# A change to a kernel

A Trainium2 kernel in Tile. Each change is traced through the code before it is run; then its result is given, and at the end why.

## The inputs

From the reference program:

~~~python
D_MODEL = 1024
BATCH = 1
SEQ = 512
DEPTH = 2
GLA_HEADS = 4
GLA_DK = 64
GLA_DV = 128
GLA_GATE_RANK = 16
GLA_GATE_TEMP = 16.0
GLA_CHUNK = 64
NSA_HEADS = 8
NSA_KV_GROUPS = 2
NSA_HPG = NSA_HEADS // NSA_KV_GROUPS
NSA_DH = 64
NSA_CMP_BLOCK = 32
NSA_CMP_STRIDE = 16
NSA_CMP_HIDDEN = 128
NSA_SEL_BLOCK = 64
NSA_TOPN = 16
NSA_WINDOW = 512
NSA_QBLOCK = 128
NSA_BRANCHES = 3
SGU_WIDTH = 2 * D_MODEL
SGU_GROUPS = 8
SGU_CHUNK = 128
FFN_HIDDEN = 4 * D_MODEL
NORM_EPS = 1e-6
NEG_BIG = -1e30
POS_BIG = 1e30
EVEN_PROJ_SIZES = (GLA_HEADS * GLA_DK, GLA_HEADS * GLA_DK, GLA_HEADS * GLA_DV, GLA_GATE_RANK, GLA_HEADS * GLA_DV, NSA_HEADS * NSA_DH, NSA_KV_GROUPS * NSA_DH, NSA_KV_GROUPS * NSA_DH, NSA_KV_GROUPS * NSA_DH, NSA_KV_GROUPS * NSA_DH, NSA_KV_GROUPS * NSA_DH, NSA_KV_GROUPS * NSA_DH, NSA_HEADS * NSA_BRANCHES)
EVEN_PROJ_WIDTH = sum(EVEN_PROJ_SIZES)
EVEN_MIX_WIDTH = GLA_HEADS * GLA_DV + NSA_HEADS * NSA_DH
DEPTH_2 = 1
GRID_W = 64
HEAD_DIM = 64
def setup_inputs(seed=0):
    out = dict(first_inputs(seed))
    for name, value in second_inputs(seed + 1).items():
        if name != "x":
            out[name + "_2"] = value
    return out
def setup_inputs(seed=0):
    import zlib
    import numpy as np
    out = dict(_drawn_inputs(seed))
    spreads = {}
    factors = {'nsa_gate_b': 4.689,
     'o_ln_g': 3.8,
     'o_ln_b': 22.564,
     'ln0_b_2': 2.8,
     'b_in_2': 8.0,
     'na_rpb_2': 42.814,
     'swa_sink_2': 64.0,
     'b_out_2': 3.355,
     'ln1_b_2': 2.782,
     'b_ff1_2': 6.871,
     'b_ff2_2': 3.332,
     'ln2_b_2': 2.795}
    for name, (base, spread) in spreads.items():
        noise = np.random.default_rng([zlib.crc32(name.encode()), seed]).standard_normal(out[name].shape)
        drawn = base * np.exp(spread * noise) if base else spread * noise
        out[name] = jnp.asarray(drawn.astype(out[name].dtype))
    for name, factor in factors.items():
        out[name] = (out[name] * factor).astype(out[name].dtype)
    return out
~~~

## The kernel

This version passes the check below. Parts that the changes do not touch are left out, as marked.

~~~python
from contextlib import ExitStack
import numpy as np
import concourse.bass as bass
import concourse.tile as tile
from concourse import mybir
F32 = mybir.dt.float32
F32R = mybir.dt.float32r
BF16 = mybir.dt.bfloat16
I32 = mybir.dt.int32
AF = mybir.ActivationFunctionType
ALU = mybir.AluOpType
AX = mybir.AxisListType.X
PSUM = bass.MemoryType.PSUM
DRAM = bass.MemoryType.DRAM
T = 512
D = 1024
FF = 4096
EPS = 1e-6
LN_EPS = 1e-5
ALPHA = 2.0 ** 0.25
NEG = -1e30
P_BIN, P_BFF1, P_OLG, P_OLB, P_BGATE, P_NG, P_LN, P_END = 0, 34, 66, 82, 98, 100, 132, 164
C_ID, C_CM, C_CADD, C_CMUL, C_RST, C_GLM, C_NAW, C_SWM, C_PERM, C_COS, C_SIN, C_TRIL, C_END = (
    0, 128, 640, 768, 896, 1408, 1536, 1664, 2048, 2176, 2688, 3200, 3328)
def constants():
    c = np.zeros((128, C_END), np.float32)
    i = np.arange(128)
    c[:, C_ID:C_ID + 128] = np.eye(128)
    c[:, C_CM + 384:C_CM + 512] = np.where(i[None, :] <= i[:, None], 0.0, NEG)
    blk = np.arange(32)
    for n in range(4):
        ok = (16 * blk[None, :] + 31 <= (128 * n + i)[:, None]) & (blk[None, :] < 31)
        c[:, C_CADD + 32 * n:C_CADD + 32 * n + 32] = np.where(ok, 0.0, NEG)
        c[:, C_CMUL + 32 * n:C_CMUL + 32 * n + 32] = ok
    c[:, C_RST:C_RST + 512] = (np.arange(512) % 64 != 0)[None, :]
    same = (i[:, None] // 64) == (i[None, :] // 64)
    c[:, C_GLM:C_GLM + 128] = same & (i[:, None] <= i[None, :])
    col = (i // 64) * 8 + i % 8
    for b in range(4):
        cs = (0, 8, 24, 32)[b]
        lo = np.clip(16 * b + col - 8, 0, 48)
        key = cs + np.arange(32)
        ok = (key[None, :] >= lo[:, None]) & (key[None, :] < lo[:, None] + 16)
        c[:, C_NAW + 32 * b:C_NAW + 32 * b + 32] = np.where(ok, 0.0, NEG)
    kk = np.arange(384)
    c[:, C_SWM:C_SWM + 384] = np.where((kk[None, :] >= i[:, None]) & (kk[None, :] <= i[:, None] + 256), 0.0, NEG)
    f32 = np.float32
    inv = np.power(f32(500000.0), -np.arange(0, 16, 2, dtype=f32) / f32(16)).astype(f32)
    ang = np.arange(512, dtype=f32)[:, None] * inv[None, :]
    cos, sin = np.cos(ang).astype(f32).T, np.sin(ang).astype(f32).T
    c[:, C_COS:C_COS + 512] = 1.0
    for b in (0, 64):
        for d in range(8):
            c[b + d, C_PERM + b + d + 8] = 1.0
            c[b + d + 8, C_PERM + b + d] = 1.0
        c[b:b + 8, C_COS:C_COS + 512] = cos
        c[b + 8:b + 16, C_COS:C_COS + 512] = cos
        c[b:b + 8, C_SIN:C_SIN + 512] = -sin
        c[b + 8:b + 16, C_SIN:C_SIN + 512] = sin
    c[:, C_TRIL:C_TRIL + 128] = i[None, :] <= i[:, None]
    return c
class WeightStream:
    def __init__(self, nc, pool, specs, par, raw_bufs=2, bufs=3):
        self.nc, self.pool, self.specs, self.par = nc, pool, specs, par
# ... lines 65 to 70 stand in the diff
            _, k, w, pieces, _, _ = self.specs[i]
            r = self.pool.tile([128, k, w], F32, name="wraw", bufs=self.raw_bufs)
            for ps, ks, cs, src in pieces:
                self.nc.sync.dma_start(r[ps, ks, cs], src)
            self.raw[i] = r
            self.loaded += 1
    def start_split(self):
        i = self.started
# ... lines 79 to 84 stand in the diff
            wh = self.pool.tile([128, k, w], F32R, name="wh", bufs=self.bufs)
            wl = self.pool.tile([128, k, w], F32R, name="wl", bufs=self.bufs)
            self.live.append(i)
        else:
            return False
        self.split[i] = (wh, wl)
        n = max(1, 512 // w)
        for a in range(0, k, n):
            self.pending.append((i, a, min(n, k - a), perm, gain))
        self.started += 1
        return True
    def tick(self):
        if not self.pending and not self.start_split():
            return
        nc = self.nc
        i, a, n, perm, gain = self.pending.pop(0)
        wh, wl = self.split[i]
        r = self.raw[i]
        if gain is None:
            parts = [slice(a, a + n)]
        else:
            parts = [slice(k, k + 1) for k in range(a, a + n)]
        for p in parts:
            views = [(r[:, p, :], wh[:, p, :], wl[:, p, :])]
            if perm:
                views = []
                for g in range(2):
                    src = r[:, p.start, 256 * g:256 * g + 256].rearrange("p (i c) -> p i c", i=4)
                    views.append([src] + [t[:, p.start, :].rearrange("p (i g c) -> p g i c", g=2, i=4)[:, g]
                                          for t in (wh, wl)])
            for src, h, lo in views:
                if gain is None:
                    nc.scalar.activation(h, src, AF.Copy)
                    nc.vector.tensor_tensor(lo, src, h.bitcast(F32), op=ALU.subtract)
                else:
                    g = self.par[:, gain + p.start:gain + p.start + 1]
                    nc.scalar.activation(h, src, AF.Copy, scale=g)
                    nc.vector.scalar_tensor_tensor(lo, in0=src, scalar=g, in1=h.bitcast(F32), op0=ALU.mult,
                                                   op1=ALU.subtract)
# ... lines 124 to 129 stand in the diff
    def take(self, key, pair=False):
        i = self.pos
        assert self.specs[i][0] == key, (self.specs[i][0], key)
        self.live = [c for c in self.live if c >= i - pair]
        while self.started <= i or (self.pending and self.pending[0][0] <= i):
            n = len(self.pending)
            self.tick()
            assert self.pending or n, key
        self.pos += 1
        return self.split.pop(i)
A_ = slice(None)
def t_spec(key, w, c0, n=256, gain=None):
    return (key, 8, n, [(A_, A_, A_, w.rearrange("(k p) c -> p k c", p=128)[:, :, c0:c0 + n])], False, gain)
def n_spec(key, w, r0, c0, perm=False, gain=None):
    return (key, 4, 512, [(A_, A_, A_, w.rearrange("(k p) c -> p k c", p=128)[:, r0 // 128:r0 // 128 + 4, c0:c0 + 512])],
            perm, None if gain is None else gain + r0 // 128)
class Kernel:
    def __init__(self, tc, ins, out, cst, first=0, last=5):
        self.tc, self.nc, self.i, self.out, self.cst = tc, tc.nc, ins, out, cst
        self.first, self.last = first, last
        self.ctx = ExitStack()
        self.tail, self.hooks = [], []
    def build(self):
        tc, nc = self.tc, self.nc
        with self.ctx as ctx:
            self.fix = ctx.enter_context(tc.tile_pool(name="fix", bufs=1))
            self.wpool = ctx.enter_context(tc.tile_pool(name="wts", bufs=1))
            self.small = ctx.enter_context(tc.tile_pool(name="small", bufs=6))
            self.ps = ctx.enter_context(tc.tile_pool(name="ps", bufs=1, space=PSUM))
            self.dram = ctx.enter_context(tc.tile_pool(name="scratch", bufs=1, space=DRAM))
            ctx.enter_context(tc.manual_schedule())
            self.body()
    def bank(self, tag, shape, dt=F32):
        return self.ps.tile(shape, dt, name="ps_" + tag, bufs={"a": 4, "b": 2, "t": 2}[tag])
    def weight_specs(self):
        i, s = self.i, []
        w1, w2, e_in, e_out = i["ffn_w1"], i["ffn_w2"], i["e_w_in"][0], i["e_w_out"][0]
        def ffn(name, w1, w2, gain=None):
            for p in range(8):
                for c in range(2):
                    s.append(t_spec(f"{name}.{p}.u{c}", w1, 512 * p + 256 * c, gain=gain))
                for c in range(2):
                    s.append(n_spec(f"{name}.{p}.d{c}", w2, 512 * p, 512 * c))
        for ph in range(self.first, self.last + 1):
            if ph in (0, 2, 4):
                getattr(self, f"specs{ph}")(s)
            if ph in (1, 3):
                ffn(f"f{ph}", w1[ph // 2], w2[ph // 2], P_NG + 8 * ph)
            if ph == 5:
                ffn("f5", i["w_ff1_2"][0], i["w_ff2_2"][0])
        return s
    def body(self):
        nc, i = self.nc, self.i
        self.ident = self.fix.tile([128, 128], F32, name="ident")
        self.par = self.fix.tile([128, P_END], F32, name="par")
        self.eps = self.fix.tile([128, 4], F32, name="eps")
        self.junk = self.fix.tile([128, 1024], BF16, name="junk")
        self.h = self.fix.tile([128, 4, D], F32, name="h")
        self.xh = self.fix.tile([128, 8, T], F32R, name="xh")
        self.xl = self.fix.tile([128, 8, T], F32R, name="xl")
        self.W = WeightStream(nc, self.wpool, self.weight_specs(), self.par)
# ... lines 191 to 199 left out
        self.W.load_upto(1)
        load_x(1)
        self.W.load_upto(2)
        load_x(2)
        load_x(3)
        for c, v in enumerate((EPS, LN_EPS, 1.0, 0.0)):
            nc.vector.memset(self.eps[:, c:c + 1], v)
        p = self.bank("t", [128, 32])
        nc.tensor.transpose(p, ng, self.ident[0:32, 0:32])
        nc.vector.tensor_copy(self.par[:, P_NG:P_NG + 32], p)
        first, last = self.first, self.last
        pre = {0: "rms", 1: "rms", 2: "rms", 3: "rms", 4: "ln0", 5: "ln1"}
        self.load_params()
        self.start(pre[first])
        for ph in range(first, last + 1):
            nxt = pre[ph + 1] if ph < last else None
            getattr(self, f"phase{ph}")(nxt)
        assert self.W.pos == len(self.W.specs)
    def load_params(self):
        nc, i = self.nc, self.i
        r = self.praw
        b_in, rows = i["b_in_2"][0], lambda ap: ap.rearrange("(r c) -> r c", c=128)
        d = nc.gpsimd.dma_start
        d(r[98:100, :], rows(i["gla_b_gate"][0]))
        d(r[0:12, :], rows(b_in[0:1536]))
        qb = b_in[1536:2048].rearrange("(g i c) -> i g c", g=2, c=64)
        for g in range(2):
            d(r[12:16, 64 * g:64 * g + 64], qb[:, g, :])
        d(r[16:34, :], rows(b_in[2048:4352]))
        d(r[34:66, :], rows(i["b_ff1_2"][0]))
        d(r[66:82, :], rows(i["o_ln_g"][0]))
        d(r[82:98, :], rows(i["o_ln_b"][0]))
        for n, v in enumerate((i["ln0_g_2"], i["ln0_b_2"], i["ln1_g_2"][0], i["ln1_b_2"][0])):
            d(self.lnr[8 * n:8 * n + 8, :], rows(v))
    def params(self):
        p = self.bank("t", [128, P_NG])
        self.nc.tensor.transpose(p, self.praw[0:P_NG, :], self.ident[0:P_NG, 0:P_NG])
        self.nc.vector.tensor_copy(self.par[:, 0:P_NG], p)
        p = self.bank("t", [128, 32])
        self.nc.tensor.transpose(p, self.lnr, self.ident[0:32, 0:32])
        self.nc.vector.tensor_copy(self.par[:, P_LN:P_END], p)
    def bcast(self, pool, name, src, bufs=1):
        n = src.shape[0]
        t = pool.tile([128, n], F32, name=name, bufs=bufs)
        self.nc.gpsimd.dma_start(t, bass.AP(tensor=src.tensor, offset=src.offset, ap=[[0, 128], [1, n]]))
        return t
    def mm3(self, ps, sh, sl, mh, ml, start, stop):
        mm = self.nc.tensor.matmul
        mm(ps, sh, mh, start=start, stop=False)
        mm(ps, sh, ml, start=False, stop=False)
        mm(ps, sl, mh, start=False, stop=stop)
    def split(self, h, lo, src, scale=None, bias=None):
        nc = self.nc
        if scale is None:
            nc.scalar.activation(h, src, AF.Copy)
            nc.vector.tensor_tensor(lo, src, h.bitcast(F32), op=ALU.subtract)
        else:
            nc.scalar.activation(h, src, AF.Copy, scale=scale)
            nc.vector.scalar_tensor_tensor(lo, in0=src, scalar=scale, in1=h.bitcast(F32),
                                           op0=ALU.mult, op1=ALU.subtract)
    def t_step(self, ps, ch, cols, tsl=slice(0, T), k0=0):
        wh, wl = ch
        n = wh.shape[1]
        for k in range(n):
# ... lines 264 to 277 stand in the diff
            self.run_tail(1)
            for th in range(2):
                for m in range(4):
                    if th == 0:
                        if m % 2 == 0:
                            chs.append(self.W.take(keys[m // 2], pair=m == 2))
                        else:
                            self.run_tail(1)
                    self.t_step(banks[m], chs[m // 2], slice(128 * (m % 2), 128 * (m % 2) + 128),
                                slice(256 * th, 256 * th + 256))
                    if th == 1:
                        evac(m, banks[m])
                        yield m
            return
        m = 0
        for key in keys:
            ch = self.W.take(key)
            for c in range(ch[0].shape[2] // 128):
                b = self.bank("b", [128, T])
                self.t_step(b, ch, slice(128 * c, 128 * c + 128))
                evac(m, b)
                m += 1
                yield m
    def rstd(self, ss, scale, eps_col, name):
        nc, s = self.nc, self.small
        n = ss.shape[1]
        v = s.tile([128, n], F32, name="rs_v")
        y = s.tile([128, n], F32, name="rs_y")
        q = s.tile([128, n], F32, name="rs_q")
        r = s.tile([128, n], F32, name="rs_r")
        nc.scalar.activation(q, ss, AF.Sqrt, scale=scale, bias=self.eps[:, eps_col:eps_col + 1])
        nc.vector.tensor_scalar(v, ss, -0.5 * scale, -0.5 * (EPS, LN_EPS)[eps_col], op0=ALU.mult, op1=ALU.add)
        nc.vector.reciprocal(y, q)
        if n == 1:
            nc.vector.scalar_tensor_tensor(q, in0=y, scalar=y, in1=v, op0=ALU.mult, op1=ALU.mult)
        else:
            nc.vector.tensor_tensor(q, y, y, op=ALU.mult)
            nc.vector.tensor_tensor(q, q, v, op=ALU.mult)
        nc.vector.scalar_tensor_tensor(r, in0=q, scalar=1.5, in1=y, op0=ALU.add, op1=ALU.mult)
        return r
    def sumsq(self, src):
        ss = self.small.tile([128, 1], F32, name="ss")
        self.nc.scalar.activation(self.junk[:, :src.shape[-1]], src, AF.Square, accum_out=ss)
        return ss
    def ln_stats(self, src, n):
        nc, s = self.nc, self.small
        st = s.tile([128, 4, 6], F32, name="bn_s")
        mv = s.tile([128, 2], F32, name="bn_mv")
        for c in range(n // 512):
            nc.vector.bn_stats(st[:, c, :], src[:, 512 * c:512 * c + 512])
        nc.vector.bn_aggr(mv, st[:, :n // 512, :])
        return mv
    def transpose8(self, src, tb, scale=None):
        nc = self.nc
        tok = slice(128 * tb, 128 * tb + 128)
        for g in range(2):
            p = self.bank("t", [128, 4, 128])
            for c in range(4):
                k = 4 * g + c
                if scale is None:
                    nc.tensor.transpose(p[:, c, :], src[:, 128 * k:128 * k + 128], self.ident)
# ... lines 339 to 344 left out
            pass
        if kind == "rms":
            def b1():
                st["ss"] = self.sumsq(h)
            def b2():
                r = self.rstd(st["ss"], 1.0 / D, 0, "pre")
                st["d"] = self.small.tile([128, 128], F32, name="diag", bufs=2)
                nc.vector.tensor_scalar(st["d"], self.ident, r, None, op0=ALU.mult)
            return [b1, b2, lambda: self.transpose8(h, tb, st["d"])]
        if kind == "ln0":
            def b1():
                st["mv"] = self.ln_stats(h, D)
            def b2():
                self.ln_hat(h, h, st["mv"])
            return [b1, b2, lambda: self.transpose_ln(h, tb, P_LN, self.acc[:, tb, :])]
        return [nothing, nothing, lambda: self.transpose_ln(self.acc[:, tb, :], tb, P_LN + 16, self.h[:, tb, :])]
    def ln_hat(self, dst, src, mv):
        nc = self.nc
        r = self.rstd(mv[:, 1:2], 1.0, 1, "ln")
        m = self.small.tile([128, 1], F32, name="nmr")
        nc.vector.scalar_tensor_tensor(m, in0=mv[:, 0:1], scalar=-1.0, in1=r, op0=ALU.mult, op1=ALU.mult)
        nc.scalar.activation(dst, src, AF.Identity, scale=r, bias=m)
    def transpose_ln(self, src, tb, col, buf):
        nc = self.nc
        tok = slice(128 * tb, 128 * tb + 128)
        for g in range(2):
            p = self.bank("t", [128, 4, 128])
            t = buf[:, 512 * g:512 * g + 512].rearrange("p (c t) -> p c t", c=4)
            for c in range(4):
                k = 4 * g + c
                nc.tensor.transpose(p[:, c, :], src[:, 128 * k:128 * k + 128], self.ident)
            for c in range(4):
                k = col + 4 * g + c
                nc.scalar.activation(t[:, c, :], p[:, c, :], AF.Identity, scale=self.par[:, k:k + 1],
                                     bias=self.par[:, k + 8:k + 9])
            self.split(self.xh[:, 4 * g:4 * g + 4, tok], self.xl[:, 4 * g:4 * g + 4, tok], t)
    def start(self, kind):
        st = [self.pre_stages(kind, tb) for tb in range(4)]
        early = kind != "rms"
        if early:
            self.params()
            self.acc = self.fix.tile([128, 4, D], F32, name="acc")
        st[0][0]()
        st[0][1]()
        self.W.ahead(4)
        st[0][2]()
        st[1][0]()
        st[1][1]()
        self.tail = [lambda: (st[1][2](), st[2][0](), st[2][1]()), lambda: (st[2][2](), st[3][0](), st[3][1]()),
                     lambda: (st[3][2](), early or self.params())]
    def nat_mid(self, kh, kl, keys, acc, init):
        nc = self.nc
        def evac(tb, c, b):
            a = acc[:, tb, 512 * c:512 * c + 512]
            if init:
                nc.scalar.activation(a, b, AF.Copy)
            else:
                nc.vector.tensor_tensor(a, a, b, op=ALU.add)
        wh, wl = self.W.take(keys[0])
        banks = [self.bank("a", [128, 512]) for _ in range(4)]
        for k in range(4):
# ... lines 406 to 412 stand in the diff
        wh, wl = self.W.take(keys[1])
        for tb in range(4):
            tok = slice(128 * tb, 128 * tb + 128)
# ... lines 416 to 422 stand in the diff
        self.mm3(ps, sh, sl, mh, ml, start, stop)
    def nat_last(self, kh, kl, keys, acc, post, nxt):
        nc = self.nc
        c0, c1 = self.W.take(keys[0]), self.W.take(keys[1], pair=True)
        st = {}
        def run(tb, n):
            if 0 <= tb < 4 and n < len(st[tb]):
                st[tb][n]()
        for s in range(4):
            tok = slice(128 * s, 128 * s + 128)
            bs = [self.bank("a", [128, 512]) for _ in range(2)]
            for ks in ((0, 1, 2), (3,)):
                for c, ch in enumerate((c0, c1)):
                    for k in ks:
                        self.mm3(bs[c], kh[:, k, tok], kl[:, k, tok], ch[0][:, k, :], ch[1][:, k, :], k == 0, k == 3)
                    if len(ks) == 1:
                        self.W.tick()
                if len(ks) == 3:
                    run(s - 2, 5)
            st[s] = post(s) + (self.pre_stages(nxt, s) if nxt else [])
            for c in range(2):
                a = acc[:, s, 512 * c:512 * c + 512]
                nc.vector.tensor_tensor(a, a, bs[c], op=ALU.add)
            run(s, 0)
            run(s - 1, 4)
            run(s, 1)
            run(s, 2)
            run(s, 3)
        self.tail = [lambda: run(3, 4), lambda: run(2, 5), lambda: run(3, 5)]
    def run_tail(self, n=3):
        for _ in range(n):
            if self.tail:
                self.tail.pop(0)()
        if not self.tail:
            hooks, self.hooks = self.hooks, []
            for f in hooks:
                f()
    def after_tail(self, f):
        if self.tail:
            self.hooks.append(f)
        else:
            f()
    def rms_post(self, acc, g):
        def make(tb):
            nc, st = self.nc, {}
            a, h = acc[:, tb, :], self.h[:, tb, :]
            def a1():
                st["ss"] = self.sumsq(a)
            def a2():
                st["r"] = self.rstd(st["ss"], 1.0 / D, 0, "post")
            def b0():
                nc.vector.scalar_tensor_tensor(a, in0=a, scalar=st["r"], in1=g, op0=ALU.mult, op1=ALU.mult)
                nc.vector.tensor_tensor(h, h, a, op=ALU.add)
            return [a1, a2, b0]
        return make
    def dump(self):
        for tb in range(4):
            self.nc.sync.dma_start(self.out[0][128 * tb:128 * tb + 128, :], self.h[:, tb, :])
    def ffn(self, name, nxt, bias, prepare, acc_init):
        nc = self.nc
        got = []
        with self.tc.tile_pool(name="ffn", bufs=2) as pool:
            for c in range(2 if nxt else 0):
                self.W.place[f"{name}.7.d{c}"] = self.home(pool, f"last{c}")
# ... lines 487 to 543 left out
    def affine(self, t, after=None):
# ... lines 545 to 599 left out
    def phase0(self, nxt):
# ... lines 601 to 610 left out
        with self.tc.tile_pool(name="nsa", bufs=1) as pool:
# ... lines 612 to 614 left out
            self.nat_last(self.no[:, 0], self.no[:, 1], ["e.on0", "e.on1"], self.acc, self.rms_post(self.acc, got["g"]), nxt)
# ... lines 616 to 619 left out
    def gla(self, pool):
# ... lines 621 to 689 left out
        chs = [self.W.take("e.v0"), self.W.take("e.v1", pair=True)]
# ... lines 691 to 759 left out
        chs = [self.W.take("e.r0"), self.W.take("e.r1", pair=True)]
# ... lines 761 to 785 left out
        for kk in range(2):
            ch = self.W.take(f"e.nq{kk}")
# ... lines 788 to 797 left out
        for slot in range(n + max(skews)):
# ... lines 799 to 803 left out
                filler(slot)
    def nsa(self, pool):
        nc, i, att, cst = self.nc, self.i, self.att, self.cst
        self.no = pool.tile([128, 2, 4, T], F32R, name="no")
        w1 = pool.tile([128, 2, 16, 128], F32, name="cw1")
        self.W.place["e.on0"] = self.home(pool, "cw1")
        for n in range(2):
            nc.sync.dma_start(w1[:, n], i["nsa_cmp_w1"][0, n].rearrange("(l p) h -> p l h", p=128))
        cm = pool.tile([128, 512], F32, name="cm")
        cmask = pool.tile([128, 2, 4, 32], F32, name="cmask")
        nc.gpsimd.dma_start(cm, cst[:, C_CM:C_CM + 512])
        nc.gpsimd.dma_start(cmask.rearrange("p a b c -> p (a b c)"), cst[:, C_CADD:C_CADD + 256])
        w2 = pool.tile([128, 3, 64], F32, name="cw2")
        for n, src in enumerate((0, 0, 1)):
            nc.gpsimd.dma_start(w2[:, n, :], i["nsa_cmp_w2"][0, src])
        pos = pool.tile([32, 128], F32, name="pos")
        nc.gpsimd.dma_start(pos, i["nsa_cmp_pos"][0].rearrange("n (l q) d -> (n l) (q d)", q=2))
        post = pool.tile([128, 32], F32, name="post")
        kc2 = [pool.tile([128, 2, T], F32, name="P", bufs=3) for _ in range(2)]
        kcm = pool.tile([128, 32], F32, name="kcm")
        vbd = pool.tile([128, 2, 4, 64], F32, name="vbd")
        nc.gpsimd.memset(vbd, 0.0)
        g4 = pool.tile([128, 2, 4, 32], F32, name="g4")
        def evac_c(n, ps):
            lo, hi = slice(0, 64), slice(64, 128)
            k = kc2[n]
            nc.scalar.activation(k[lo, 0, :], ps[lo], AF.Copy)
            nc.scalar.activation(k[hi, 1, 0:511], ps[hi, 1:512], AF.Copy)
            nc.vector.tensor_copy(k[hi, 0, 0:511], ps[lo, 1:512])
            nc.vector.tensor_copy(k[lo, 1, :], ps[hi])
        for _ in self.t_phase(["e.c"], evac_c):
            pass
        p = self.bank("t", [128, 32])
        nc.tensor.transpose(p, pos, self.ident[0:32, 0:32])
        nc.vector.tensor_copy(post, p)
        def compress(n):
            p = self.bank("b", [128, 64])
            for lp in range(16):
                nc.tensor.matmul(p[:, 0:1], w1[:, n, lp, :], post[:, 16 * n + lp:16 * n + lp + 1],
                                 start=lp == 0, stop=lp == 15)
            hb = self.small.tile([128, 1], F32, name="hb")
            nc.vector.tensor_copy(hb, p[:, 0:1])
            p = self.bank("b", [128, 2, 31])
            for lp in range(16):
                nc.tensor.matmul(p, w1[:, n, lp, :], kc2[n][:, :, 2 * lp:2 * lp + 481:16], start=lp == 0, stop=lp == 15)
            g = pool.tile([128, 2, 32], F32, name="cg", bufs=2)
            nc.vector.memset(g, 0.0)
            nc.scalar.activation(g[:, :, 0:31], p, AF.Gelu_apprx_tanh, bias=hb)
            return g
        def k_cmp(g):
            p = self.bank("b", [128, 2, 32])
            nc.tensor.matmul(p, w2[:, 0:2, :].rearrange("p a b -> p (a b)"), g, start=True, stop=True)
            for hp in range(2):
                r = slice(64 * hp, 64 * hp + 64)
                nc.vector.tensor_copy(kcm[r, :], p[r, hp, :])
        def v_cmp(g):
            nc.vector.tensor_copy(g4, g[:, :, None, :].to_broadcast([128, 2, 4, 32]))
            p = self.bank("b", [128, 2, 64])
            for hp in range(2):
                nc.tensor.matmul(p[:, hp, :], g4[:, hp].rearrange("p a b -> p (a b)"), w2[:, 2, :], start=True, stop=True)
                for j in range(4):
# ... lines 865 to 870 stand in the diff
        def cmp_unit(n):
            tok = slice(128 * n, 128 * n + 128)
            d = {}
            def s1():
                ps = [self.bank("a", [128, 4, 32]) for _ in range(2)]
                for j in range(8):
                    r = slice(64 * (j // 4), 64 * (j // 4) + 64)
                    nc.tensor.matmul(ps[j // 4][:, j % 4, :], att[r, j % 4, tok], kcm[r, :], start=True, stop=True)
                s = pool.tile([128, 8, 32], F32, name="cs", bufs=2)
                m = self.small.tile([128, 8], F32, name="cmx")
                rs = self.small.tile([128, 8], F32, name="crs")
                b8 = [128, 8, 32]
                for g in range(2):
                    nc.vector.tensor_tensor(s[:, 4 * g:4 * g + 4, :], ps[g], cmask[:, 0, n, :][:, None, :].to_broadcast([128, 4, 32]),
                                            op=ALU.add)
                nc.vector.tensor_reduce(m, s, axis=AX, op=ALU.max)
                nc.vector.tensor_tensor(s, s, m[:, :, None].to_broadcast(b8), op=ALU.subtract)
                nc.scalar.activation(s, s, AF.Exp)
                nc.vector.tensor_tensor(s, s, cmask[:, 1, n, :][:, None, :].to_broadcast(b8), op=ALU.mult)
                nc.vector.tensor_reduce(rs, s, axis=AX, op=ALU.add)
                nc.vector.tensor_scalar(rs, rs, 1e-30, None, op0=ALU.max)
                nc.vector.reciprocal(rs, rs)
                nc.vector.tensor_tensor(rs, rs, self.gates[:, n, 0::3], op=ALU.mult)
                nc.vector.tensor_tensor(s, s, rs[:, :, None].to_broadcast(b8), op=ALU.mult)
                d["s"] = s
            def s2():
                p = self.bank("t", [128, 2, 128])
                for g in range(2):
                    nc.tensor.transpose(p[:, g, :], d["s"][:, 4 * g:4 * g + 4, :].rearrange("p a b -> p (a b)"), self.ident)
                pct[n] = pool.tile([128, 2, 128], F32, name="pct", bufs=2)
                nc.scalar.activation(pct[n], p, AF.Copy)
            return [s1, s2, None]
        oacc = {}
        def unit(n, q, br):
            tok, nk = slice(128 * n, 128 * n + 128), 128 * n + 128
            d = {}
            def s1():
                P = pool.tile([128, 2, T], F32, name="P", bufs=3)
                sm = self.small.tile([128, 2], F32, name="sm")
                D_ = pool.tile([128, 2, 128], F32, name="Dg", bufs=3)
                for hp in range(2):
                    r = slice(64 * hp, 64 * hp + 64)
                    s = self.bank("a", [128, T])
                    nc.tensor.matmul(s[:, :nk], att[r, q, tok], att[r, 3 + br, :nk], start=True, stop=True)
                    mx = self.small.tile([128, 1], F32, name="mx")
                    nc.vector.tensor_tensor_reduce(out=P[:, hp, :nk], in0=s[:, :nk], in1=cm[:, 512 - nk:], scale=-1.0,
                                                   scalar=3e38, op0=ALU.add, op1=ALU.min, accum_out=mx)
                    nc.scalar.activation(P[:, hp, :nk], P[:, hp, :nk], AF.Exp, scale=-1.0, bias=mx,
                                         accum_out=sm[:, hp:hp + 1])
                nc.vector.reciprocal(sm, sm)
                for hp in range(2):
                    gc = 3 * (q + 4 * hp) + br
                    nc.vector.tensor_scalar(D_[:, hp, :], self.ident, sm[:, hp:hp + 1], self.gates[:, n, gc:gc + 1],
                                            op0=ALU.mult, op1=ALU.mult)
                d["P"], d["D"] = P, D_
            def s2():
                PT = pool.tile([128, 2, 4, 128], F32, name="PT", bufs=2)
                for hp in range(2):
                    p = self.bank("t", [128, 4, 128])
                    for kb in range(n + 1):
                        nc.tensor.matmul(p[:, kb, :], d["P"][:, hp, 128 * kb:128 * kb + 128], d["D"][:, hp, :],
# ... lines 932 to 980 left out
    def phase4(self, nxt):
# ... lines 982 to 986 left out
        with self.tc.tile_pool(name="att2", bufs=1) as pool:
# ... lines 988 to 1054 left out
            for kk in range(2):
                ch = self.W.take(f"a.qb{kk}")
# ... lines 1057 to 1182 left out
        with self.tc.tile_pool(name="mix", bufs=1) as pool:
            self.W.place["a.o10"] = self.home(pool, "last")
# ... lines 1185 to 1187 left out
            for mp in range(4):
# ... lines 1189 to 1196 left out
                for which, key in ((0, f"a.ga{mp}"), (1, f"a.gb{mp}")):
                    for _ in self.t_phase([key], evac_g(which)):
                        pass
                wh, wl = self.W.take(f"a.br{mp}")
                for m in range(2):
                    cols = slice(128 * m, 128 * m + 128)
                    for which, o in ((0, no), (1, so)):
# ... lines 1204 to 1207 left out
                        self.W.tick()
# ... lines 1209 to 1239 left out
    def phase2(self, nxt):
        nc, i = self.nc, self.i
        got = {}
        with self.tc.tile_pool(name="sgu", bufs=1) as pool:
# ... lines 1244 to 1251 left out
            for c in range(2):
                self.W.place[f"s.o3{c}"] = home(c)
            wst = pool.tile([128, 8, 128], F32, name="wst")
            bsb = self.bcast(pool, "bsb", i["o_b_s"][0].rearrange("g t -> (g t)"))
            ones = pool.tile([128, 128], F32, name="ones")
            nc.vector.memset(ones, 1.0)
            def prepare():
                raw = self.fix.tile([128, 4, D], F32, name="acc")
                ws, tril = raw[:, 0, :].rearrange("p (g s) -> p g s", g=8), raw[:, 1, 0:128]
                nc.gpsimd.dma_start(ws, i["o_w_s"][0].rearrange("g t s -> t g s"))
                nc.gpsimd.dma_start(tril, self.cst[:, C_TRIL:C_TRIL + 128])
                nc.gpsimd.tensor_tensor(ws, ws, tril[:, None, :].to_broadcast([128, 8, 128]), op=ALU.mult)
                got["ws"] = ws
                got["g"] = self.bcast(self.fix, "g_post", i["norm_g"][1, 1])
            self.after_tail(prepare)
            st = self.small.tile([128, 4, 4, 6], F32, name="sgu_st", bufs=1)
            for c in range(4):
                chs = [self.W.take(f"s.v{c}0"), self.W.take(f"s.v{c}1", pair=True)]
                for tb in range(4):
                    b = self.bank("b", [128, 512])
                    self.n_step(b, chs, tb)
                    if c == 0:
                        self.run_tail(1)
                    dst = v[:, tb, 512 * c:512 * c + 512]
                    nc.scalar.activation(dst, b, AF.Gelu_apprx_tanh)
                    nc.vector.bn_stats(st[:, tb, c, :], dst)
                    if c == 1 and tb < 2:
                        p = self.bank("t", [128, 4, 128])
                        for g in range(4):
                            nc.tensor.transpose(p[:, g, :], got["ws"][:, 4 * tb + g, :], self.ident)
                        nc.scalar.activation(wst[:, 4 * tb:4 * tb + 4, :], p, AF.Copy)
            def norm_v():
                mv = self.small.tile([128, 4, 2], F32, name="sgu_mv", bufs=1)
                for tb in range(4):
                    nc.vector.bn_aggr(mv[:, tb, :], st[:, tb, :, :])
                r = self.rstd(mv[:, :, 1], 1.0, 0, "sgu")
                for tb in range(4):
                    nc.vector.tensor_scalar(v[:, tb, :], v[:, tb, :], mv[:, tb, 0:1], r[:, tb:tb + 1],
                                            op0=ALU.subtract, op1=ALU.mult)
            norm_v()
            acc = self.fix.tile([128, 4, D], F32, name="acc")
            for p in range(4):
                yh = pool.tile([128, 4, T], F32R, name="yh")
                yl = pool.tile([128, 4, T], F32R, name="yl")
                def evac(m, ps):
                    ct = 4 * p + m
                    g = ct // 2
                    u = pool.tile([128, T], F32, name="u", bufs=2)
                    nc.scalar.activation(u, ps, AF.Gelu_apprx_tanh)
                    mix = self.bank("a", [128, 4, 128])
                    rs = self.bank("t", [128, 128])
                    nc.tensor.matmul(rs, ones, wst[:, g, :], start=True, stop=True)
                    for tb in range(4):
                        nc.tensor.matmul(mix[:, tb, :], v[:, tb, 128 * ct:128 * ct + 128], wst[:, g, :],
                                         start=True, stop=True)
                    cc = pool.tile([128, 128], F32, name="cc", bufs=2)
                    nc.vector.scalar_tensor_tensor(cc, in0=rs, scalar=self.par[:, P_OLB + ct:P_OLB + ct + 1],
                                                   in1=bsb[:, 128 * g:128 * g + 128], op0=ALU.mult, op1=ALU.add)
                    y = pool.tile([128, 4, 128], F32, name="y")
                    nc.vector.scalar_tensor_tensor(y, in0=mix, scalar=self.par[:, P_OLG + ct:P_OLG + ct + 1],
                                                   in1=cc[:, None, :].to_broadcast([128, 4, 128]),
                                                   op0=ALU.mult, op1=ALU.add)
                    nc.vector.tensor_tensor(u, u, y.rearrange("p a b -> p (a b)"), op=ALU.mult)
# ... lines 1315 to 1320 stand in the diff
                        pass
                else:
                    self.nat_last(yh, yl, keys, acc, self.rms_post(acc, got["g"]), nxt)
                    if not nxt:
                        self.run_tail()
        if not nxt:
            self.dump()
_INS = ["x", "norm_g", "ffn_w1", "ffn_w2", "e_w_in", "e_w_out", "gla_w_gate", "gla_b_gate", "gla_norm",
        "nsa_gate_b", "nsa_cmp_pos", "nsa_cmp_w1", "nsa_cmp_w2", "o_w_in", "o_ln_g", "o_ln_b", "o_w_s",
        "o_b_s", "o_w_out", "ln0_g_2", "ln0_b_2", "w_in_2", "b_in_2", "na_rpb_2", "swa_sink_2",
        "w_branch_na_2", "w_branch_swa_2", "w_out_2", "b_out_2", "ln1_g_2", "ln1_b_2", "w_ff1_2",
        "b_ff1_2", "w_ff2_2", "b_ff2_2", "ln2_g_2", "ln2_b_2"]
_OUTS = [((1, 512, 1024), "float32")]
def kernel(**inputs):
    import concourse.bacc as _bacc
    import concourse.tile as _tile
    from concourse import mybir as _mybir
    from concourse.bass_utils import run_bass_kernel_spmd as _run
    nc = _bacc.Bacc("TRN2", target_bir_lowering=False, num_devices=1)
    arrays, aps = {}, {}
    given = {name: inputs[name] for name in _INS}
    given["consts"] = constants()
    for name, a in given.items():
        a = np.ascontiguousarray(a)
        arrays[f"in_{name}_dram"] = a
        aps[name] = nc.dram_tensor(f"in_{name}_dram", a.shape, _mybir.dt.from_np(a.dtype), kind="ExternalInput").ap()
    outs = []
    for n, (shape, dtype) in enumerate(_OUTS):
        dt = _mybir.dt.from_np(np.dtype(dtype))
        outs.append(nc.dram_tensor(f"out_{n}_dram", shape, dt, kind="ExternalOutput").ap())
    cst = aps.pop("consts")
    with _tile.TileContext(nc) as tc:
        Kernel(tc, aps, outs[0], cst).build()
    r = _run(nc, [arrays], core_ids=[0])
    got = tuple(r.results[0][f"out_{n}_dram"] for n in range(len(_OUTS)))
    return got[0]
~~~

## The check

Each version is built for the chip and then run in the instruction-level simulator with its race detector on. The run must end, and the outputs must be finite and agree with the reference within bounds. A version can fail by a data race, a semaphore race, a deadlock, NaN or inf, wrong values, a read of memory that it has not written, or a refusal by the build. The simulator fills memory that was never written with NaN and refuses most reads of bytes that still belong to an earlier tile. Tile gives a tile its slot at its first write; tiles of one tag take their slots in the order in which the code first writes them, while other ready work may be reordered; a deadlock over slots is found when the kernel is built.

## Change 1, to the kernel above

~~~diff
--- before.py
+++ after.py
@@ -65,6 +65,7 @@
         self.raw_bufs, self.bufs = raw_bufs, bufs
         self.loaded, self.pos, self.started, self.done = 0, 0, 0, 0
         self.raw, self.split, self.pending, self.place, self.live = {}, {}, [], {}, []
+        self.hold = {"e.on0", "s.o30", "s.o31"}
     def load_upto(self, n):
         while self.loaded < min(n, len(self.specs)):
             i = self.loaded
@@ -79,6 +80,8 @@
         if i >= min(self.loaded, len(self.specs)):
             return False
         key, k, w, _, perm, gain = self.specs[i]
+        if key in self.hold:
+            return False
         if key in self.place:
             wh, wl = self.place[key]()
         elif len(self.live) < self.bufs:
@@ -124,6 +127,10 @@
         if not self.pending:
             self.raw.pop(i)
             self.load_upto(i + 1 + self.raw_bufs)
+    def beat(self):
+        self.tick()
+        if self.started - (1 if self.pending else 0) - self.pos < 2:
+            self.tick()
     def ahead(self, n):
         for _ in range(n):
             self.tick()
@@ -264,14 +271,14 @@
             self.mm3(ps[:, tsl], wh[:, k, cols], wl[:, k, cols], self.xh[:, k0 + k, tsl], self.xl[:, k0 + k, tsl],
                      k0 + k == 0, k0 + k == 7)
             if k % 4 == 3:
-                self.W.tick()
+                self.W.beat()
     def n_step(self, ps, chs, tb):
         tok = slice(128 * tb, 128 * tb + 128)
         for k in range(8):
             wh, wl = chs[k // 4]
             self.mm3(ps, self.xh[:, k, tok], self.xl[:, k, tok], wh[:, k % 4, :], wl[:, k % 4, :], k == 0, k == 7)
             if k % 4 == 3:
-                self.W.tick()
+                self.W.beat()
     def t_phase(self, keys, evac, halves=False):
         if halves:
             chs, banks = [], [self.bank("a", [128, T]) for _ in range(4)]
@@ -406,7 +413,7 @@
             for tb in range(4):
                 tok = slice(128 * tb, 128 * tb + 128)
                 self.mm3_nat(banks[tb], kh[:, k, tok], kl[:, k, tok], wh[:, k, :], wl[:, k, :], k == 0, k == 3)
-            self.W.tick()
+            self.W.beat()
         for tb in range(4):
             evac(tb, 0, banks[tb])
         yield 0
@@ -416,7 +423,7 @@
             b = self.bank("a", [128, 512])
             for k in range(4):
                 self.mm3_nat(b, kh[:, k, tok], kl[:, k, tok], wh[:, k, :], wl[:, k, :], k == 0, k == 3)
-            self.W.tick()
+            self.W.beat()
             evac(tb, 1, b)
         yield 1
     def mm3_nat(self, ps, sh, sl, mh, ml, start, stop):
@@ -865,6 +872,7 @@
                     nc.vector.tensor_copy(vbd[32 * j:32 * j + 32, hp, j, :], p[32 * j:32 * j + 32, hp, :])
         gk = compress(0)
         gv = compress(1)
+        self.W.hold.discard("e.on0")
         k_cmp(gk)
         v_cmp(gv)
         pct = {}
@@ -1315,6 +1323,8 @@
                     self.split(yh[:, m, :], yl[:, m, :], u)
                 for _ in self.t_phase([f"s.u{p}0", f"s.u{p}1"], evac):
                     pass
+                if p == 3:
+                    self.W.hold -= {"s.o30", "s.o31"}
                 keys = [f"s.o{p}0", f"s.o{p}1"]
                 if p < 3:
                     for _ in self.nat_mid(yh, yl, keys, acc, p == 0):
~~~

### Trace

1. The diff, hunk by hunk.
 - `__init__` adds `self.hold = {"e.on0", "s.o30", "s.o31"}`, a Python set.
 - `start_split` returns False for a held key, before `place` and `live` are consulted.
 - `beat` is a new method: one `tick`, and a second one while fewer than two finished chunks are untaken.
 - `t_step`, `n_step` and both halves of `nat_mid` call `beat` where `tick` stood. Tags touched: `wraw`, `wh`, `wl` and the placed homes.
 - `nsa` discards `e.on0` after `compress(1)`.
 - `phase2` removes the two `s.o3` keys after the `t_phase` of p = 3.
 No shape, PSUM tag or hand-written semaphore changes.

2. Operands of a tick. A second `tick` emits the same pair as the first: `nc.scalar.activation(h, src, AF.Copy)` and a VectorE subtract, or the gain forms. All operands are in SBUF; nothing new touches PSUM. Both engines may write SBUF according to the Trainium skill's SBUF page. The VectorE inputs `src` and `h` start at partition 0, so the skill's different-quadrant hang condition does not arise. Only the place in the instruction stream moves.

3. Beat by hand. Take a `t_spec` chunk: k = 8, w = 256, n = 512 // 256 = 2, hence four pieces. An `n_spec` chunk has k = 4, w = 512, n = 1, hence also four.
 Suppose pos = 5, started = 6, pending = 2. The first tick leaves one pending. Then 6 - 1 - 5 = 0 < 2, so a second tick empties pending, pops `raw[5]` and calls `load_upto(5 + 1 + 2)`, that is, up to index 7.
 A next beat can start index 6 if `len(self.live) < 3`. With started = 7, pending empty and pos = 5 the count is 2, and the beat stops at one tick. If nothing can start, `tick` returns without harm.

4. Can the faster pace allocate a fourth `wh` while three are still needed? `start_split` demands `len(self.live) < self.bufs` with bufs = 3. `take` prunes to `c >= i - pair`. In `t_phase` with halves, `take(keys[1], pair=True)` keeps i - 1 and i, both read through th = 1, and one slot is left for i + 1. In `n_step` the pair of `s.v` chunks is kept the same way.
 In `nat_mid`, `take(keys[1])` drops the first chunk only after every matmul that uses `banks` has been written. So the chunk whose slot goes to the new tile has its reads earlier in the program. The printed callers close this; the takes at 690 and 760 show `pair=True` in the lines given.

5. The raw buffers. `wraw` has two. Index i + 2 is allocated only after `raw.pop(i)`, whose split instructions are then already written, so the load waits on earlier work. Two ticks in one beat that straddle a chunk end pop one raw and then work on the other; the guard `i >= min(self.loaded, ...)` stops a start on an unloaded chunk. The bytes are written by the load before the split reads them.

6. Placed homes are where an early start could hurt, because they bypass `live`. `self.W.place["e.on0"] = self.home(pool, "cw1")` takes the tag of `w1`, bufs = 1, and `w1` is read in `compress(0)` and `compress(1)`. Would a beat in `t_phase(["e.c"])` start `e.on0` before those reads, and so make the new tile wait on reads behind it? The hold returns False through `e.c`. The discard stands after `gv = compress(1)`, the last printed reader of `w1`; `k_cmp` and `v_cmp` read `w2`. So the new tile's first write follows all reads of the old one.

7. Does the hold also cover the time before `place` is set? `place["e.on0"]` is set at the start of `nsa`. With the hold, `e.on0` goes to its home whenever it starts.

8. The `s.o3` homes. `home(c)` is defined in lines left out (1244 to 1251), so the tag cannot be read. The hold delays both keys until the `t_phase` of p = 3 ends; by then the last `evac` (m = 3, ct = 15, g = 7) has written its reads of `v`, `wst`, `bsb` and `ones`. The hold can only move these starts later. After it, `yh` and `yl` remain to be read, as does `acc`.

9. Can the hold trip `assert self.pending or n, key` in `take`? That needs a `take` of a held key, or of a later chunk, while it is held. `e.on0` is taken in `nat_last` of `phase0`, whose argument `self.no` is made in `nsa`. For p = 3, `take("s.u31")` precedes `s.o30` in the specs, since takes follow spec order by the key assertion, so it needs no held chunk.
 Then `nat_last` takes `s.o30`: started equals its index, pending is empty, it is no longer held, and its raw was loaded when the chunk two before finished. The first tick leaves three pieces, so the assertion holds. `s.o31` behaves the same way with raw loaded at `s.u31`'s end.
 A hidden take of a chunk after `e.on0` but before the discard would fail; the printed order shows only `e.c` there.

10. Could a one-piece chunk now meet that assertion with n = 0? It would have to start inside `take`. Beats start chunks earlier, and the held ones all follow four-piece arithmetic. The keys after them start no earlier than their predecessors finish, and `nat_last` still ticks.

11. Other placed keys: `a.o10` uses tag `last` and the ffn chunks use `last{c}`. These names match no other printed tile of those pools, and they are registered when the pool opens, many chunks before their turn. An earlier first write there displaces no printed tile. Most of lines 1185 to 1239 are hidden; the printed ones show nothing against it.

12. Gains and inputs at the new, earlier points. A phase 1 or 3 split reads `self.par[:, gain...]` at P_NG columns, written in `body` before the first phase; `params` writes other columns. The factor, the rounding and the subtraction are unchanged, so the values agree with those of the slower pace.

13. Engine order. An early split on ScalarE may wait for its weight load on the sync queue. That load, and any DMA before it there, depends only on instructions written earlier, by steps 4 to 6, so no cycle forms through the queues. The cost is stall time.

14. Weighing. The riskiest new access is the write of `e.on0` into the `cw1` slot under a faster stream; `if key in self.hold: return False` with the discard after `compress(1)` closes it. For `s.o30` and `s.o31` the later start closes the printed readers. What remains open is hidden homes and hidden takes. The forecast is that the version runs to the end with matching outputs.

Verdict before the run: it passes the check (chance of passing: 86 in 100).

### Result

The version passed the check.

## Why change 1 passed

A near version deadlocked:

~~~text
DeadlockException: Deadlock detected!
Tile h_2879 (needed by I-2880, InstDMACopy from kernel.py::618) is waiting for a slot of tag 'h' (without tag= or offset=, a tile's tag is its name) of pool 'fix' (bufs=1); all of that tag's slots are held by h_375.
Tile cw1_1428 (needed by I-1429, InstActivation from kernel.py::117) is waiting for a slot of tag 'cw1' (without tag= or offset=, a tile's tag is its name) of pool 'nsa' (bufs=1); all of that tag's slots are held by cw1_1353.
[cut]
~~~

From that version to this one:

~~~diff
--- before.py
+++ after.py
@@ -66,4 +66,5 @@
         self.loaded, self.pos, self.started, self.done = 0, 0, 0, 0
         self.raw, self.split, self.pending, self.place, self.live = {}, {}, [], {}, []
+        self.hold = {"e.on0", "s.o30", "s.o31"}
     def load_upto(self, n):
         while self.loaded < min(n, len(self.specs)):
@@ -80,4 +81,6 @@
             return False
         key, k, w, _, perm, gain = self.specs[i]
+        if key in self.hold:
+            return False
         if key in self.place:
             wh, wl = self.place[key]()
@@ -870,4 +873,5 @@
         gk = compress(0)
         gv = compress(1)
+        self.W.hold.discard("e.on0")
         k_cmp(gk)
         v_cmp(gv)
@@ -1320,4 +1324,6 @@
                 for _ in self.t_phase([f"s.u{p}0", f"s.u{p}1"], evac):
                     pass
+                if p == 3:
+                    self.W.hold -= {"s.o30", "s.o31"}
                 keys = [f"s.o{p}0", f"s.o{p}1"]
                 if p < 3:
~~~

The easiest break is the home of `e.on0`. `self.W.place["e.on0"] = self.home(pool, "cw1")` names the tag of `w1`, in a pool with `bufs=1`, and `w1` is read by the matmuls of `compress(0)` and `compress(1)`. `beat` can run a second `tick`, so during `t_phase(["e.c"])` the stream can reach `e.on0` before those reads are written.

The near version shows it: `cw1_1428`, first written by the `InstActivation` of line 117, which by the diff's line numbers is the `AF.Copy` without a gain in `tick`, waits for the slot held by `cw1_1353`; the only other printed tile of that tag is `w1`. The rule comes from the stated check and the message: a tile gets its slot at its first write, and with one slot the old tile must be finished. Its remaining reads stood behind that write: `tc.manual_schedule()` keeps each engine's written order, and the matmuls of `compress(1)` need ScalarE copies of `evac_c` written after it, so the wait could not end. The `h_2879` wait is likely a consequence; its line is not printed, so this is not shown.

Here `if key in self.hold: return False` stops the start, and `self.W.hold.discard("e.on0")` stands after `gv = compress(1)`, the last printed reader of `w1`. `k_cmp` and `v_cmp` read `w2`.

The two `s.o3` keys are released after the p = 3 `t_phase`. The printed part of the message names no fault there; no version holding only `e.on0` is shown, so whether these two holds are needed stays open. The build deadlock gives no program, so nothing reaches a chip.

The trace in hindsight. Step 6 decided it: it asked whether a beat in `t_phase(["e.c"])` could start `e.on0` before the reads of `w1`, and closed that with the hold and the place of the discard. The near version's `cw1` wait confirms the question was real. The counts in steps 3 and 9 hold: four pieces per chunk, three left after the first tick. Steps 8 and 11 rested partly on left-out lines (`home(c)`, the body of `home`), and step 9 on the unprinted order of `specs0`; step 13's claim about earlier DMAs on the sync queue was an inference. The pass settles these for the build and the simulator: no slot cycle and no failed `take` assertion occurred.

To carry over. When a change lets a weight stream run further ahead under `tc.manual_schedule()`, check each chunk placed in another tile's single slot: its first write must not stand ahead of work on its engine that a remaining read of the old tile needs. A first write after the last written read of the old tile is safe, and a hold lifted after that read gives this; the hold must be lifted before the chunk is taken.
